# Block with gated convolution, RWKV time mixing and gated feed-forward

A Trainium2 kernel in Tile, and a series of changes to it. Each change is traced through the code, then its result is given.

The kernel normalises and modulates the input in `head`, then forms the input, output and feed-forward projections on TensorE from `float32r` high and low parts, three matmuls per product in `mm3`. `stream` runs weight units through two `ws` buffers and, after each of a unit's eight steps, advances generator lanes that carry the RWKV scan, its preparation, the convolution and the modulation vectors. The PSUM tiles come from the pools `ps` (tag `acc`) and `bg` (tags `ee`, `gg`, `g2`, `yy`, `fp`), and the branch results are spilled to the DRAM tile `mix`. After the `rp` block, the output projection and the feed-forward add into `x1`, and a final normalisation writes the result. Waits come from tracked tile accesses, and a tile that reuses a slot waits until every accessor of the earlier tile is done.

## The inputs

The reference program's inputs, by name, type and shape:

~~~text
x: float32 [1, 512, 2048]
c: float32 [1, 2048]
w_ada: float32 [1, 2048, 12288]
b_ada: float32 [1, 12288]
norm1_g: float32 [1, 2048]
w_in: float32 [1, 2048, 5568]
tshift_mu: float32 [1, 3520]
conv_w: float32 [1, 31, 1024]
conv_b: float32 [1, 1024]
conv_gn_g: float32 [1, 1024]
conv_gn_b: float32 [1, 1024]
w0: float32 [1, 1024]
w_w2: float32 [1, 96, 1024]
a0: float32 [1, 1024]
a_w2: float32 [1, 96, 1024]
g_w2: float32 [1, 256, 1024]
k_k: float32 [1, 1024]
k_a: float32 [1, 1024]
r_k: float32 [1, 16, 64]
lnx_g: float32 [1, 1024]
lnx_b: float32 [1, 1024]
w_out: float32 [1, 2048, 2048]
norm2_g: float32 [1, 2048]
w_ff1: float32 [1, 2048, 5632]
w_ff3: float32 [1, 2048, 5632]
w_ff2: float32 [1, 5632, 2048]
norm_f_g: float32 [2048]
~~~

## The kernel

This version passes the check below.

~~~python
import math
from contextlib import ExitStack
import concourse.bass as bass
import concourse.tile as tile
from concourse import mybir
from concourse._compat import with_exitstack
F32 = mybir.dt.float32
F32R = mybir.dt.float32r
AF = mybir.ActivationFunctionType
ALU = mybir.AluOpType
AX = mybir.AxisListType
PSUM = bass.MemoryType.PSUM
DRAM = bass.MemoryType.DRAM
P = 128
T = 512
D = 2048
KB = D // P
NT = T // P
CW = 1024
NB = CW // P
C = 64
NC = T // C
DFF = 5632
NF = DFF // P
TAPS = 31
RWKV0 = 2 * CW
LORA0 = RWKV0 + 3 * CW
LORA = 448
DECAY = math.exp(-0.5)
LN_SCALE = 2.0 ** 16
class Block:
    def __init__(self, ctx, tc, ins, out):
        self.ctx, self.tc, self.nc = ctx, tc, tc.nc
        self.i = ins
        self.out = out
        e = ctx.enter_context
        self.const = e(tc.tile_pool(name="const", bufs=1))
        self.act = e(tc.tile_pool(name="act", bufs=1))
        self.ps = e(tc.tile_pool(name="ps", bufs=1, space=PSUM))
        self.dram = e(tc.tile_pool(name="spill", bufs=1, space=DRAM))
    def acc(self):
        return self.ps.tile([P, 512], F32, name="acc", bufs=3)
    def row_acc(self):
        if self.rowp is not None:
            return self.rowp.tile([P, 512], F32, name="row", bufs=5)
        self.nrow += 1
        return self.gg() if self.nrow % 4 == 0 else self.acc()
    def aux(self):
        return self.bg.tile([P, 512], F32, name="ee", bufs=1)
    def gg(self):
        return self.bg.tile([P, 512], F32, name="gg", bufs=1)
    def g2(self):
        return self.bg.tile([P, 512], F32, name="g2", bufs=1)
    def mm(self, out, lhsT, rhs, start, stop):
        self.nc.tensor.matmul(out, lhsT=lhsT, rhs=rhs, start=start, stop=stop, skip_group_check=True)
    def mm3(self, out, wh, wl, xh, xl, start, stop):
        self.mm(out, wh, xh, start, False)
        self.mm(out, wh, xl, False, False)
        self.mm(out, wl, xh, False, stop)
    def split(self, hi, lo, x):
        self.nc.scalar.copy(out=hi, in_=x)
        self.nc.vector.tensor_tensor(out=lo, in0=x, in1=hi.bitcast(F32), op=ALU.subtract)
    def setup(self):
        nc, cp = self.nc, self.const
        g = nc.gpsimd
        self.table, self.last_fn = None, None
        self.ones = cp.tile([P, P], F32, name="ones")
        g.memset(self.ones, 1.0)
        self.ident = cp.tile([P, P], F32, name="ident")
        g.memset(self.ident, 0.0)
        g.affine_select(out=self.ident, in_=self.ident, pattern=[[-1, P]], compare_op=ALU.not_equal,
                        fill=1.0, base=0, channel_multiplier=1)
        self.cols_head()
        self.bo = cp.tile([P, P], F32, name="bo")
        g.memset(self.bo, 0.0)
        g.memset(self.bo[0:64, 0:64], 1.0)
        g.memset(self.bo[64:128, 64:128], 1.0)
        self.cen = cp.tile([P, P], F32, name="cen")
        nc.vector.scalar_tensor_tensor(out=self.cen, in0=self.bo, scalar=-1.0 / 64, in1=self.ident,
                                       op0=ALU.mult, op1=ALU.add)
        self.gm = cp.tile([P, 2, C], F32, name="gm")
        g.memset(self.gm, 1.0)
        for h in range(2):
            for q in range(2):
                g.affine_select(out=self.gm[h * 64:(h + 1) * 64, q], in_=self.gm[h * 64:(h + 1) * 64, q],
                                pattern=[[1, C]], compare_op=ALU.is_ge if q else ALU.is_gt,
                                fill=0.0, base=0, channel_multiplier=-1)
        self.bd = cp.tile([P, 4, 16], F32, name="bd")
        g.memset(self.bd, 1.0)
        for h in range(2):
            v = self.bd[h * 64:(h + 1) * 64]
            g.affine_select(out=v, in_=v, pattern=[[-16, 4], [0, 16]], compare_op=ALU.is_ge,
                            fill=0.0, base=0, channel_multiplier=1)
            g.affine_select(out=v, in_=v, pattern=[[16, 4], [0, 16]], compare_op=ALU.is_ge,
                            fill=0.0, base=15, channel_multiplier=-1)
        self.m16 = cp.tile([P, 4, 16], F32, name="m16")
        g.memset(self.m16, 0.0)
        g.tensor_copy(out=self.m16[:, 1], in_=self.bd[:, 0])
        g.tensor_copy(out=self.m16[:, 3], in_=self.bd[:, 2])
        self.rmask = cp.tile([P, NC, C], F32, name="rmask")
        g.memset(self.rmask, 1.0)
        g.memset(self.rmask[:, :, 0:1], 0.0)
        self.bias = cp.tile([P, 8], F32, name="bias")
        for j, v in enumerate((1e-24 * LN_SCALE, -1e-24, 0.5 * math.log(LN_SCALE), 64e-5, 1e-5, 1e-6)):
            g.memset(self.bias[:, j:j + 1], v)
        self.cols_rest()
    def columns(self, name, parts):
        nc = self.nc
        rows = self.act.tile([P, P], F32, name="rows", bufs=1)
        nc.gpsimd.memset(rows, 0.0)
        at, where = 0, {}
        for dst, ap in parts:
            n, w = ap.shape
            nc.sync.dma_start(out=rows[at:at + n, 0:w], in_=ap)
            where[dst] = (at, n)
            at += n
        pt = self.aux()
        nc.tensor.transpose(out=pt[:, 0:P], in_=rows, identity=self.ident)
        cols = self.const.tile([P, P], F32, name=name)
        nc.vector.tensor_copy(out=cols, in_=pt[:, 0:P])
        return {k: cols[:, a:a + n] for k, (a, n) in where.items()}
    def cols_head(self):
        i = self.i
        r = lambda ap: ap.rearrange("a (n p) -> (a n) p", p=P)
        self.col = {}
        self.col.update(self.columns("colA", [
            ("c", r(i["c"])), ("b_ada", r(i["b_ada"])), ("norm1_g", r(i["norm1_g"]))]))
        sc = self.const.tile([P, KB], F32, name="sc")
        self.fn(sc, self.col["c"], AF.Silu)
        self.sc = sc
    def cols_rest(self):
        i, nc = self.i, self.nc
        r = lambda ap: ap.rearrange("a (n p) -> (a n) p", p=P)
        mu = i["tshift_mu"]
        lo = 3 * CW
        parts = [("mu", r(mu[:, 0:lo])), ("mu_w", mu[:, lo:lo + 96]), ("mu_a", mu[:, lo + 96:lo + 192]),
                 ("mu_g", r(mu[:, lo + 192:lo + 448]))]
        for n in ("norm2_g", "conv_b", "conv_gn_g", "conv_gn_b", "w0", "a0", "k_k", "k_a", "lnx_g", "lnx_b"):
            parts.append((n, r(i[n])))
        parts.append(("r_k", i["r_k"].rearrange("a (n two) p -> (a n) (two p)", two=2)))
        self.col.update(self.columns("colB", parts))
        cw = i["conv_w"].rearrange("a t (n p) -> (a t n) p", p=P)
        half = 16 * NB
        a = self.columns("colC", [("w", cw[0:half])])["w"]
        b = self.columns("colD", [("w", cw[half:])])["w"]
        self.tap = lambda t, n: (a if t < 16 else b)[:, (t % 16) * NB + n:(t % 16) * NB + n + 1]
        nmu = 28
        at = self.col["mu"]
        om = self.const.tile([P, 28], F32, name="om")
        for k, s, n in (("mu", 0, 24), ("mu_w", 24, 1), ("mu_a", 25, 1), ("mu_g", 26, 2)):
            nc.vector.tensor_scalar(out=om[:, s:s + n], in0=self.col[k], scalar1=-1.0, scalar2=1.0,
                                    op0=ALU.mult, op1=ALU.add)
            self.col["om" + k[2:]] = om[:, s:s + n]
        oka = self.const.tile([P, NB], F32, name="oka")
        nc.vector.tensor_scalar(out=oka, in0=self.col["k_a"], scalar1=-1.0, scalar2=1.0,
                                op0=ALU.mult, op1=ALU.add)
        self.col["ok_a"] = oka
    SETS = {AF.Exp: "exp_and_others", AF.Ln: "natural_log",
            AF.Sigmoid: "sigmoid_and_others", AF.Tanh: "sigmoid_and_others",
            AF.Silu: "silu_and_others", AF.Sqrt: "sqrt_and_others"}
    def fn(self, out, in_, func, **kw):
        name = self.SETS[func]
        nc, tc = self.nc, self.tc
        with ExitStack() as st:
            if self.last_fn is not None:
                st.enter_context(tc.issue_after(self.last_fn))
            if name != self.table:
                self.last_fn = nc.scalar.preload_act_table_set(name).ins
                self.table = name
            with tc.issue_after(self.last_fn):
                self.last_fn = nc.scalar.activation(out=out, in_=in_, func=func, **kw).ins
    def col_unit(self, w, col, xh, xl, done):
        u = {}
        def load(ws):
            self.nc.sync.dma_start(out=ws.rearrange("p (k c) -> p k c", c=P),
                                   in_=w[:, col:col + P].rearrange("(k p) c -> p k c", p=P))
        def step(j, hi, lo):
            if j == 0:
                u["acc"] = self.acc()
            for k in (2 * j, 2 * j + 1):
                a = slice((k % 4) * P, (k % 4 + 1) * P)
                self.mm3(u["acc"], hi[k // 4][:, a], lo[k // 4][:, a], xh[k], xl[k], k == 0, k == KB - 1)
            if j == 7:
                done(u["acc"])
        return load, step
    def row_unit(self, w, k0, cc, xh, xl, accs, first, last, done=None):
        def load(ws):
            self.nc.sync.dma_start(out=ws.rearrange("p (k c) -> p k c", c=512),
                                   in_=w[k0 * P:(k0 + 4) * P, cc * 512:(cc + 1) * 512].rearrange("(k p) c -> p k c", p=P))
        def step(j, hi, lo):
            if j == 0 and first:
                accs.extend(self.row_acc() for _ in range(NT))
            k = j // 2
            for t in (2 * (j % 2), 2 * (j % 2) + 1):
                ts = slice(t * P, (t + 1) * P)
                self.mm3(accs[t], xh[k][:, ts], xl[k][:, ts], hi[k], lo[k], first and k == 0, last and k == 3)
                if last and k == 3 and done:
                    done(t, accs[t])
        return load, step
    def stream(self, units, lanes):
        pend = []
        def fetch():
            u = next(units, None)
            if u is None:
                return
            ws = self.w.tile([P, D], F32, name="ws", bufs=2)
            u[0](ws)
            pend.append([u[1], ws, [], []])
        def split(p, q):
            h = self.w.tile([P, 512], F32R, name="wh", bufs=5)
            l = self.w.tile([P, 512], F32R, name="wl", bufs=5)
            self.split(h, l, p[1][:, q * 512:(q + 1) * 512])
            p[2].append(h)
            p[3].append(l)
        for _ in range(2):
            fetch()
        for q in range(4):
            split(pend[0], q)
        while pend:
            cur = pend.pop(0)
            fetch()
            for j in range(8):
                cur[0](j, cur[2], cur[3])
                if pend and j % 2 == 1:
                    split(pend[0], j // 2)
                for l in lanes:
                    next(l, None)
    def shift(self, out, ps, mu, om):
        n = out.shape[0]
        self.nc.scalar.activation(out=out, in_=ps[0:n], func=AF.Identity, scale=om[0:n])
        self.nc.vector.scalar_tensor_tensor(out=out[:, 1:T], in0=ps[0:n, 0:T - 1], scalar=mu[0:n],
                                            in1=out[:, 1:T], op0=ALU.mult, op1=ALU.add)
    def xh_tile(self):
        return self.act.tile([P, T], F32R, name="xh", bufs=KB)
    def xl_tile(self):
        return self.act.tile([P, T], F32R, name="xl", bufs=KB)
    def rstd_tokens(self, ss, out):
        nc = self.nc
        self.fn(out, ss, AF.Sqrt, scale=1.0 / D, bias=self.bias[:, 5:6])
        nc.vector.reciprocal(out=out, in_=out)
        t = self.const.tile(list(out.shape), F32, name="newton", bufs=2)
        nc.vector.tensor_scalar(out=t, in0=ss, scalar1=-0.5 / D, scalar2=-0.5e-6, op0=ALU.mult, op1=ALU.add)
        nc.vector.tensor_tensor(out=t, in0=t, in1=out, op=ALU.mult)
        nc.vector.tensor_tensor(out=t, in0=t, in1=out, op=ALU.mult)
        nc.vector.scalar_tensor_tensor(out=out, in0=t, scalar=1.5, in1=out, op0=ALU.add, op1=ALU.mult)
    def rstd_rows(self, pool, x, junk):
        nc = self.nc
        ss = pool.tile([P, 4], F32, name="ss", bufs=4)
        for j in range(2):
            nc.scalar.activation(out=junk[j], in_=x[:, j * 1024:(j + 1) * 1024], func=AF.Square,
                                 accum_out=ss[:, j:j + 1])
        nc.vector.tensor_tensor(out=ss[:, 2:3], in0=ss[:, 0:1], in1=ss[:, 1:2], op=ALU.add)
        self.rstd_tokens(ss[:, 2:3], ss[:, 3:4])
        return ss[:, 3:4]
    def head(self):
        nc, i = self.nc, self.i
        v = nc.vector
        b_ada = self.col["b_ada"]
        G = 2
        W = G * P
        NW = LORA + 3 * P
        starts = [0, 96, 192, 320, LORA, LORA + P, LORA + 2 * P]
        with self.tc.tile_pool(name="head", bufs=1) as hp:
            big = lambda: hp.tile([P, D], F32, name="wa", bufs=7)
            load = {}
            def loads(g):
                for part in (1, 0):
                    for half in range(2):
                        wa = big()
                        c0 = part * D + g * W
                        nc.sync.dma_start(out=wa.rearrange("p (k c) -> p k c", c=W),
                                          in_=i["w_ada"][0, half * 1024:(half + 1) * 1024, c0:c0 + W]
                                          .rearrange("(k p) c -> p k c", p=P))
                        load[g, part, half] = wa
            def loads_in(g):
                wi = hp.tile([P, G, NW], F32, name="wi", bufs=2)
                rows = i["w_in"][0, g * W:(g + 1) * W, :].rearrange("(k p) c -> p k c", p=P)
                nc.sync.dma_start(out=wi[:, :, 0:LORA], in_=rows[:, :, LORA0:LORA0 + LORA])
                for a in range(3):
                    c0 = RWKV0 + a * CW
                    nc.sync.dma_start(out=wi[:, :, LORA + a * P:LORA + (a + 1) * P], in_=rows[:, :, c0:c0 + P])
                load[g] = wi
            xs = [big() for _ in range(NT)]
            for t in range(NT):
                nc.sync.dma_start(out=xs[t], in_=i["x"][0, t * P:(t + 1) * P, :])
            loads(0)
            loads_in(0)
            ss = hp.tile([P, NT, 4], F32, name="ss")
            sq = hp.tile([P, NT], F32, name="sq")
            rs = hp.tile([P, NT], F32, name="rs")
            for t in range(NT):
                for j in range(4):
                    nc.scalar.activation(out=self.acc(), in_=xs[t][:, j * 512:(j + 1) * 512],
                                         func=AF.Square, accum_out=ss[:, t, j:j + 1])
            v.tensor_reduce(out=sq, in_=ss, axis=AX.X, op=ALU.add)
            self.rstd_tokens(sq, rs)
            for t in range(NT):
                v.tensor_scalar(out=xs[t], in0=xs[t], scalar1=rs[:, t:t + 1], scalar2=None, op0=ALU.mult)
            xn = []
            for k in range(KB):
                pt = self.acc()
                for t in range(NT):
                    nc.tensor.transpose(out=pt[:, t * P:(t + 1) * P], in_=xs[t][:, k * P:(k + 1) * P],
                                        identity=self.ident)
                xk = hp.tile([P, T], F32, name="xn", bufs=KB)
                (nc.scalar.copy if k % 2 else v.tensor_copy)(out=xk, in_=pt)
                xn.append(xk)
            scp = hp.tile([P, KB, 32], F32, name="scp")
            nc.gpsimd.memset(scp, 0.0)
            v.tensor_copy(out=scp[:, :, 0:1], in_=self.sc[:, :].rearrange("p (k o) -> p k o", o=1))
            bsc = hp.tile([P, KB], F32, name="bsc")
            v.tensor_scalar(out=bsc, in0=b_ada[:, KB:2 * KB], scalar1=1.0, scalar2=None, op0=ALU.add)
            accs = [self.acc() for _ in range(3)] + [self.bg.tile([P, 512], F32, name=n, bufs=1)
                                                     for n in ("yy", "fp", "ee", "g2")]
            self.xh, self.xl = [], []
            def mods(g):
                mod = self.gg()
                sh = hp.tile([P, W], F32, name="sh", bufs=2)
                for r in range(KB):
                    q = r % 4
                    a = slice((r % 8) * W, (r % 8 + 1) * W)
                    self.mm(mod[q * 32:(q + 1) * 32, 0:W], scp[:, r, :], load[g, 1, r // 8][:, a], r < 4, r >= 12)
                    if r == 0:
                        v.tensor_scalar(out=sh, in0=load[g, 0, 0][:, a], scalar1=self.sc[:, 0:1], scalar2=None,
                                        op0=ALU.mult)
                    else:
                        v.scalar_tensor_tensor(out=sh, in0=load[g, 0, r // 8][:, a], scalar=self.sc[:, r:r + 1],
                                               in1=sh, op0=ALU.mult, op1=ALU.add)
                md = hp.tile([P, W], F32, name="md", bufs=2)
                nc.scalar.copy(out=md, in_=mod[:, 0:W])
                return sh, md
            def make_h(g, sh, md):
                col = self.gg()
                for j in range(G):
                    self.mm(col[:, j:j + 1], sh[:, j * P:(j + 1) * P], self.ones[:, 0:1], True, True)
                    self.mm(col[:, G + j:G + j + 1], md[:, j * P:(j + 1) * P], self.ones[:, 0:1], True, True)
                s1 = hp.tile([P, 2 * G], F32, name="s1", bufs=2)
                ks = slice(g * G, (g + 1) * G)
                v.tensor_tensor(out=s1[:, 0:G], in0=col[:, 0:G], in1=b_ada[:, ks], op=ALU.add)
                v.tensor_tensor(out=s1[:, G:], in0=col[:, G:2 * G], in1=bsc[:, ks], op=ALU.add)
                v.tensor_tensor(out=s1[:, G:], in0=s1[:, G:], in1=self.col["norm1_g"][:, ks], op=ALU.mult)
                for j in range(G):
                    k = g * G + j
                    v.tensor_scalar(out=xn[k], in0=xn[k], scalar1=s1[:, G + j:G + j + 1], scalar2=s1[:, j:j + 1],
                                    op0=ALU.mult, op1=ALU.add)
                    h, l = self.xh_tile(), self.xl_tile()
                    self.split(h, l, xn[k])
                    self.xh.append(h)
                    self.xl.append(l)
            def weights(g):
                out = []
                for j in range(G):
                    wh = hp.tile([P, NW], F32R, name="wih", bufs=2)
                    wl = hp.tile([P, NW], F32R, name="wil", bufs=2)
                    self.split(wh, wl, load[g][:, j])
                    out.append((wh, wl))
                return out
            def main(g, ws):
                for j in range(G):
                    k = g * G + j
                    wh, wl = ws[j]
                    for a, s in zip(accs, starts):
                        self.mm3(a, wh[:, s:s + P], wl[:, s:s + P], self.xh[k], self.xl[k], k == 0, k == KB - 1)
            NG = KB // G
            m = mods(0)
            for g in range(NG):
                if g + 1 < NG:
                    loads(g + 1)
                    loads_in(g + 1)
                make_h(g, *m)
                ws = weights(g)
                if g + 1 < NG:
                    m = mods(g + 1)
                main(g, ws)
            self.lora(accs[:4])
        return accs[4:]
    def lora(self, ps):
        nc, c = self.nc, self.col
        cp = self.const
        self.th = cp.tile([P, T], F32, name="th")
        self.xa = cp.tile([P, T], F32, name="xa")
        self.sg = [cp.tile([P, T], F32, name=f"sg{j}") for j in range(2)]
        self.shift(self.th[0:96], ps[0], c["mu_w"], c["om_w"])
        self.fn(self.th[0:96], self.th[0:96], AF.Tanh)
        self.shift(self.xa[0:96], ps[1], c["mu_a"], c["om_a"])
        for j in range(2):
            self.shift(self.sg[j], ps[2 + j], c["mu_g"][:, j:j + 1], c["om_g"][:, j:j + 1])
            self.fn(self.sg[j], self.sg[j], AF.Sigmoid)
    def rwkv_in(self, b, name, ps):
        c, k = self.col, "rkv".index(name)
        t = self.rp.tile([P, T], F32, name=name, bufs=2 if name == "v" else 1)
        self.shift(t, ps, c["mu"][:, 8 * k + b:8 * k + b + 1], c["om"][:, 8 * k + b:8 * k + b + 1])
        self.rkv[name] = t
    def tmp(self):
        return self.rp.tile([P, T], F32, name="e", bufs=3)
    def rwkv_pre(self, b):
        nc, c, i, rp = self.nc, self.col, self.i, self.rp
        s, v, pe, g = nc.scalar, nc.vector, nc.tensor, nc.gpsimd
        r, k, vv = (self.rkv[n] for n in "rkv")
        one = lambda n: c[n][:, b:b + 1]
        cs = slice(b * P, (b + 1) * P)
        ch = lambda t: t.rearrange("p (n c) -> p n c", c=C)
        A, B = slice(0, 64), slice(64, 128)
        l1 = rp.tile([P, 2, P], F32, name="l1")
        nc.sync.dma_start(out=l1[0:96, 0], in_=i["w_w2"][0, :, cs])
        nc.sync.dma_start(out=l1[0:96, 1], in_=i["a_w2"][0, :, cs])
        l2 = rp.tile([P, 2, P], F32, name="l2", bufs=2)
        nc.sync.dma_start(out=l2, in_=i["g_w2"][0, :, cs].rearrange("(k p) c -> p k c", p=P))
        yield
        za = self.aux()
        self.mm(za, l1[0:96, 1], self.xa[0:96], True, True)
        a = rp.tile([P, T], F32, name="a")
        self.fn(a, za, AF.Sigmoid, bias=one("a0"))
        sq = self.tmp()
        s.activation(out=sq, in_=k, func=AF.Square, scale=one("k_k"))
        yield
        zw = self.aux()
        self.mm(zw, l1[0:96, 0], self.th[0:96], True, True)
        dl = self.tmp()
        self.fn(dl, zw, AF.Sigmoid, bias=one("w0"))
        yield
        L = self.tmp()
        v.tensor_tensor_scan(out=L, data0=self.rmask.rearrange("p n c -> p (n c)"), data1=dl, initial=0.0,
                             op0=ALU.mult, op1=ALU.add)
        ssq = self.aux()
        self.mm(ssq, self.bo, sq, True, True)
        yield
        pe_ = rp.tile([P, NC, C + 1], F32, name="pe_", bufs=2)
        g.memset(pe_[:, :, 0:1], 1.0)
        self.fn(pe_[:, :, 1:C + 1], ch(L), AF.Exp, scale=-DECAY)
        pi = rp.tile([P, T], F32, name="pi")
        self.fn(pi, L, AF.Exp, scale=DECAY)
        yield
        rn = self.tmp()
        s.activation(out=rn, in_=ssq, func=AF.Relu, bias=self.bias[:, 1:2])
        self.fn(rn, rn, AF.Ln, scale=LN_SCALE, bias=self.bias[:, 0:1])
        self.fn(rn, rn, AF.Exp, scale=-0.5, bias=self.bias[:, 2:3])
        yield
        kn = rp.tile([P, T], F32, name="kn")
        v.scalar_tensor_tensor(out=kn, in0=k, scalar=one("k_k"), in1=rn, op0=ALU.mult, op1=ALU.mult)
        ar = rp.tile([P, NC, 2, C], F32, name="ar", bufs=2)
        bk = rp.tile([P, NC, 3, C], F32, name="bk")
        v.scalar_tensor_tensor(out=ar[:, :, 0], in0=ch(kn), scalar=-1.0, in1=pe_[:, :, 0:C],
                               op0=ALU.mult, op1=ALU.mult)
        yield
        v.tensor_tensor(out=kn, in0=kn, in1=a, op=ALU.mult)
        v.tensor_tensor(out=bk[:, :, 0], in0=ch(kn), in1=ch(pi), op=ALU.mult)
        s.copy(out=bk[64:P, :, 2], in_=bk[64:P, :, 0])
        yield
        mp = ch(self.gg())
        for n in range(NC):
            self.mm(mp[A, n], bk[A, n, 0], ar[A, n, 0], True, True)
            self.mm(mp[B, n], bk[B, n, 0], ar[B, n, 0], True, True)
            if n == NC // 2 - 1:
                yield
        M = rp.tile([P, NC, C], F32, name="M")
        mask = lambda q: self.gm[:, q:q + 1].broadcast_to([P, NC, C])
        v.tensor_tensor(out=M, in0=mp, in1=mask(0), op=ALU.mult)
        X = {}
        inv = self.inverse(M, X)
        next(inv)
        yield
        s.activation(out=a, in_=a, func=AF.Identity, scale=one("k_a"), bias=c["ok_a"][:, b:b + 1])
        v.tensor_tensor(out=k, in0=k, in1=a, op=ALU.mult)
        yield
        v.tensor_tensor(out=bk[:, :, 1], in0=ch(k), in1=ch(pi), op=ALU.mult)
        v.tensor_tensor(out=ar[:, :, 1], in0=ch(r), in1=pe_[:, :, 1:C + 1], op=ALU.mult)
        yield
        v.scalar_tensor_tensor(out=r, in0=r, scalar=one("r_k"), in1=k, op0=ALU.mult, op1=ALU.mult)
        bon = self.aux()
        self.mm(bon, self.bo, r, True, True)
        yield
        bv = rp.tile([P, T], F32, name="bv", bufs=2)
        v.tensor_tensor(out=bv, in0=vv, in1=bon, op=ALU.mult)
        yield
        for _ in inv:
            yield
        self.scans.append((b, vv, ar, bk, pe_, bv, l2, X["x"]))
    def inverse(self, M, res):
        nc, rp = self.nc, self.rp
        g, v, s = nc.gpsimd, nc.vector, nc.scalar
        A, B = slice(0, 64), slice(64, 128)
        ch = lambda t: t.rearrange("p (n c) -> p n c", c=C)
        q4 = lambda t: t.rearrange("p n (q i) -> p n q i", i=16)
        mb = lambda m: m.rearrange("p (o q) i -> p o (q i)", o=1).broadcast_to([P, NC, C])
        w64 = lambda: rp.tile([P, NC, C], F32, name="w64", bufs=2)
        w = w64()
        g.tensor_tensor(out=w, in0=M, in1=mb(self.bd), op=ALU.mult)
        dg = rp.tile([P, NC, 16], F32, name="dg")
        w4 = q4(w)
        g.tensor_tensor(out=dg, in0=w4[:, :, 0], in1=w4[:, :, 1], op=ALU.add)
        g.tensor_tensor(out=dg, in0=dg, in1=w4[:, :, 2], op=ALU.add)
        g.tensor_tensor(out=dg, in0=dg, in1=w4[:, :, 3], op=ALU.add)
        lane = rp.tile([64, 16, 16], F32, name="lane")
        d0 = self.dram.tile([NC, P, 16], F32, name="d0", bufs=2)
        g.dma_start(out=d0.rearrange("n p i -> p n i"), in_=dg)
        g.dma_start(out=lane.rearrange("l s i -> l (s i)"),
                    in_=d0.rearrange("n (a s) i -> (n a) (s i)", s=16))
        r16 = w64()
        g.tensor_tensor(out=r16, in0=M, in1=mb(self.m16), op=ALU.mult)
        x = rp.tile([64, 16, 16], F32, name="xl16")
        g.memset(x, 0.0)
        g.memset(x.rearrange("l c i -> l (c i)")[:, 0:256:17], 1.0)
        tmp = rp.tile([64, 16, 16], F32, name="tmp16")
        yield
        for i in range(1, 16):
            v.tensor_tensor(out=tmp[:, 0:i, 0:i], in0=x[:, 0:i, 0:i],
                            in1=lane[:, 0:i, i:i + 1].rearrange("l s o -> l o s").broadcast_to([64, i, i]),
                            op=ALU.mult)
            v.tensor_reduce(out=x[:, 0:i, i:i + 1], in_=tmp[:, 0:i, 0:i], axis=AX.X, op=ALU.add)
            if i % 3 == 0:
                yield
        xt = rp.tile([64, 16, 16], F32, name="tmp16")
        s.copy(out=xt, in_=x.rearrange("l c i -> l i c"))
        out = []
        for src, nm, nb in ((x, "D16", 2), (xt, "T16", 1)):
            d = rp.tile([P, NC, 16], F32, name="dd")
            d1 = self.dram.tile([NC, P, 16], F32, name=nm + "d", bufs=2)
            g.dma_start(out=d1.rearrange("n (a s) i -> (n a) (s i)", s=16), in_=src.rearrange("l s i -> l (s i)"))
            g.dma_start(out=d, in_=d1.rearrange("n p i -> p n i"))
            full = rp.tile([P, NC, 4, 16], F32, name=nm, bufs=nb)
            out.append((full, d))
            yield
        yield
        yield
        for full, d in out:
            g.tensor_tensor(out=full, in0=d.rearrange("p n (o i) -> p n o i", o=1).broadcast_to([P, NC, 4, 16]),
                            in1=self.bd.rearrange("p (o q) i -> p o q i", o=1).broadcast_to([P, NC, 4, 16]),
                            op=ALU.mult)
            yield
        yield
        yield
        d16, t16 = (f.rearrange("p n q i -> p n (q i)") for f, _ in out)
        def prod(lhsT, rhs):
            p = ch(self.gg())
            for n in range(NC):
                for h in (A, B):
                    self.mm(p[h, n], lhsT[h, n], rhs[h, n], True, True)
            return p
        w1 = w64()
        wp = prod(r16, t16)
        s.copy(out=w1, in_=wp)
        yield
        tp = prod(d16, w1)
        v.tensor_tensor(out=t16, in0=t16, in1=tp, op=ALU.add)
        yield
        dp = prod(w1, d16)
        v.tensor_tensor(out=d16, in0=d16, in1=dp, op=ALU.add)
        yield
        p = ch(self.gg())
        w2 = rp.tile([P, NC, 32], F32, name="w32")
        for n in range(NC):
            for h in (0, 64):
                lo, hi = slice(h, h + 32), slice(h + 32, h + 64)
                self.mm(p[hi, n, 0:32], M[lo, n, 32:64], t16[lo, n, 0:32], True, True)
        for h in (0, 64):
            hi = slice(h + 32, h + 64)
            (s.copy if h else v.tensor_copy)(out=w2[hi], in_=p[hi, :, 0:32])
        yield
        for n in range(NC):
            for h in (0, 64):
                lo, hi = slice(h, h + 32), slice(h + 32, h + 64)
                self.mm(p[lo, n, 32:64], w2[hi, n], d16[hi, n, 32:64], True, True)
        for h in (0, 64):
            lo = slice(h, h + 32)
            (s.copy if h else v.tensor_copy)(out=d16[lo, :, 32:64], in_=p[lo, :, 32:64])
        res["x"] = d16
        yield
    def rwkv_scan(self, b, vv, ar, bk, pe_, bv, l2, X):
        nc, c, rp = self.nc, self.col, self.rp
        s, v, pe = nc.scalar, nc.vector, nc.tensor
        one = lambda n: c[n][:, b:b + 1]
        ch = lambda t: t.rearrange("p (n c) -> p n c", c=C)
        f = lambda t: t.rearrange("p a c -> p (a c)")
        A, B = slice(0, 64), slice(64, 128)
        mask = lambda q: self.gm[:, q:q + 1].broadcast_to([P, NC, C])
        UV = rp.tile([P, NC, 2, C], F32, name="UV")
        vp = ch(self.g2())
        for n in range(NC):
            tk = slice(n * C, (n + 1) * C)
            self.mm(vp[B, n], vv[A, tk], self.cen[A, A], True, True)
            self.mm(vp[A, n], vv[B, tk], self.cen[B, B], True, True)
        s.copy(out=UV[B, :, 0], in_=vp[B])
        s.copy(out=UV[A, :, 1], in_=vp[A])
        yield
        N = self.tmp()
        npp = ch(self.g2())
        for n in range(NC):
            self.mm(npp[B, n], bk[A, n, 1], ar[A, n, 0], True, True)
            self.mm(npp[A, n], bk[B, n, 1], ar[B, n, 0], True, True)
        v.tensor_tensor(out=ch(N), in0=npp, in1=mask(0), op=ALU.mult)
        N = ch(N)
        yield
        bkT = rp.tile([P, 2, NC, C], F32, name="bkT")
        for h, (hs, k0) in enumerate(((A, 0), (B, 1))):
            tp = ch(self.g2())
            for n in range(NC):
                pe.transpose(out=tp[:, n], in_=f(bk[hs, n, k0:k0 + 2]), identity=self.ident[hs, hs])
            s.copy(out=bkT[:, h], in_=tp)
            yield
        Q = rp.tile([P, 2, NC, C], F32, name="Q")
        for h, (hs, top, bot) in enumerate(((A, 0, 1), (B, 1, 0))):
            qp = ch(self.g2())
            for n in range(NC):
                self.mm(qp[A, n], bk[hs, n, top], ar[hs, n, 1], True, True)
                self.mm(qp[B, n], bk[hs, n, bot], ar[hs, n, 1], True, True)
            v.tensor_tensor(out=Q[:, h], in0=qp, in1=mask(1), op=ALU.mult)
            yield
        nvp = ch(self.g2())
        for n in range(NC):
            self.mm(nvp[A, n], N[B, n], UV[B, n, 0], True, True)
            self.mm(nvp[B, n], N[A, n], UV[A, n, 1], True, True)
        NV = rp.tile([P, NC, C], F32, name="NV")
        s.copy(out=NV, in_=nvp)
        yield
        Y = self.bg.tile([P, 512], F32, name="yy", bufs=1)
        S = None
        for n in range(NC):
            fp = self.bg.tile([P, 512], F32, name="fp", bufs=1)
            if S is None:
                F = NV[:, n]
            else:
                self.mm(fp[A, 0:C], ar[A, n, 0], S[A], True, True)
                self.mm(fp[B, 0:C], ar[B, n, 0], S[B], True, True)
                F = rp.tile([P, C], F32, name="F", bufs=2)
                v.tensor_tensor(out=F, in0=fp[:, 0:C], in1=NV[:, n], op=ALU.add)
            yield
            self.mm(fp[A, C:2 * C], X[A, n], F[A], True, True)
            self.mm(fp[B, C:2 * C], X[B, n], F[B], True, True)
            v.tensor_copy(out=UV[A, n, 0], in_=fp[A, C:2 * C])
            s.copy(out=UV[B, n, 1], in_=fp[B, C:2 * C])
            tk = slice(n * C, (n + 1) * C)
            if S is not None:
                self.mm(Y[A, tk], S[A], ar[A, n, 1], True, False)
                self.mm(Y[B, tk], S[B], ar[B, n, 1], True, False)
            yield
            if n < NC - 1:
                self.mm(fp[A, 2 * C:3 * C], bkT[:, 0, n], UV[:, n, 0], True, True)
                self.mm(fp[B, 2 * C:3 * C], bkT[:, 1, n], UV[:, n, 1], True, True)
                Sn = rp.tile([P, C], F32, name="S", bufs=2)
                pc = pe_[:, n, C:C + 1]
                if S is None:
                    v.tensor_scalar(out=Sn, in0=fp[:, 2 * C:3 * C], scalar1=pc, scalar2=None, op0=ALU.mult)
                else:
                    v.scalar_tensor_tensor(out=Sn, in0=fp[:, 2 * C:3 * C], scalar=pc, in1=Sp,
                                           op0=ALU.mult, op1=ALU.add)
            self.mm(Y[A, tk], UV[:, n, 0], Q[:, 0, n], S is None, True)
            self.mm(Y[B, tk], UV[:, n, 1], Q[:, 1, n], S is None, True)
            if n < NC - 1:
                S = Sn
                if n < NC - 2:
                    Sp = rp.tile([P, C], F32, name="Sp", bufs=2)
                    s.activation(out=Sp, in_=S, func=AF.Identity, scale=pe_[:, n + 1, C:C + 1])
            yield
        y2 = self.tmp()
        s.activation(out=y2, in_=Y, func=AF.Square)
        yield
        var = self.aux()
        self.mm(var, self.bo, y2, True, True)
        self.fn(y2, var, AF.Ln, scale=1.0 / 64, bias=self.bias[:, 3:4])
        self.fn(y2, y2, AF.Exp, scale=-0.5)
        yield
        o = self.tmp()
        v.scalar_tensor_tensor(out=o, in0=Y, scalar=one("lnx_g"), in1=y2, op0=ALU.mult, op1=ALU.mult)
        v.scalar_tensor_tensor(out=o, in0=o, scalar=one("lnx_b"), in1=bv, op0=ALU.add, op1=ALU.add)
        gp = self.aux()
        for j in range(2):
            self.mm(gp, l2[:, j], self.sg[j], j == 0, j == 1)
        yield
        v.tensor_tensor(out=o, in0=o, in1=gp, op=ALU.mult)
        nc.sync.dma_start(out=self.mix[NB + b], in_=o)
        yield
    def conv_val(self, b, ps):
        self.cval = ps
    def conv_gate(self, b, ps):
        nc, rp = self.nc, self.rp
        sg = self.tmp()
        self.fn(sg, ps, AF.Sigmoid)
        u = rp.tile([P, TAPS - 1 + T], F32, name="cu")
        nc.gpsimd.memset(u[:, 0:TAPS - 1], 0.0)
        nc.vector.tensor_tensor(out=u[:, TAPS - 1:], in0=self.cval, in1=sg, op=ALU.mult)
        self.convs.append((b, u))
    def conv(self, b, u):
        nc, c, rp = self.nc, self.col, self.rp
        s, v = nc.scalar, nc.vector
        one = lambda n: c[n][:, b:b + 1]
        y = [rp.tile([P, T], F32, name=f"cy{j}") for j in range(2)]
        v.tensor_scalar(out=y[0], in0=u[:, 0:T], scalar1=self.tap(0, b), scalar2=one("conv_b"),
                        op0=ALU.mult, op1=ALU.add)
        v.tensor_scalar(out=y[1], in0=u[:, 1:1 + T], scalar1=self.tap(1, b), scalar2=None, op0=ALU.mult)
        for t in range(2, TAPS):
            v.scalar_tensor_tensor(out=y[t % 2], in0=u[:, t:t + T], scalar=self.tap(t, b), in1=y[t % 2],
                                   op0=ALU.mult, op1=ALU.add)
            if t % 2:
                yield
        v.tensor_tensor(out=y[0], in0=y[0], in1=y[1], op=ALU.add)
        yield
        yc = self.aux()
        self.mm(yc, self.cen, y[0], True, True)
        yield
        s.copy(out=y[0], in_=yc)
        s.activation(out=y[1], in_=y[0], func=AF.Square)
        yield
        var = self.aux()
        self.mm(var, self.bo, y[1], True, True)
        self.fn(y[1], var, AF.Ln, scale=1.0 / 64, bias=self.bias[:, 4:5])
        self.fn(y[1], y[1], AF.Exp, scale=-0.5)
        yield
        o = self.tmp()
        v.scalar_tensor_tensor(out=o, in0=y[0], scalar=one("conv_gn_g"), in1=y[1], op0=ALU.mult, op1=ALU.mult)
        self.fn(o, o, AF.Silu, bias=one("conv_gn_b"))
        nc.sync.dma_start(out=self.mix[b], in_=o)
        yield
    def ada(self, part, cc, pool):
        nc = self.nc
        c0 = part * D + cc * 512
        acc = pool.tile([P, 512], F32, name="ada")
        nc.gpsimd.memset(acc, 0.0)
        nc.sync.dma_start(out=acc[0:1], in_=self.i["b_ada"][0:1, c0:c0 + 512])
        def load(r):
            wa = self.w.tile([P, 512], F32, name="wa", bufs=3)
            nc.sync.dma_start(out=wa, in_=self.i["w_ada"][0, r * P:(r + 1) * P, c0:c0 + 512])
            return wa
        was = [load(0), load(1)]
        yield
        yield
        for r in range(KB):
            if r + 2 < KB:
                was.append(load(r + 2))
            nc.vector.scalar_tensor_tensor(out=acc, in0=was[r], scalar=self.sc[:, r:r + 1],
                                           in1=acc, op0=ALU.mult, op1=ALU.add)
            yield
        yield
        yield
        self.acc_ada = acc
    def ada_rows(self, part, cc, out, pool, psum):
        yield from self.ada(part, cc, pool)
        p = psum()
        self.mm(p, self.ones, self.acc_ada, True, True)
        self.nc.scalar.copy(out=out[:, cc * 512:(cc + 1) * 512], in_=p)
    def ada_cols(self, part, cc, out, pool, psum):
        yield from self.ada(part, cc, pool)
        p = psum()
        for j in range(4):
            self.mm(p[:, j:j + 1], self.acc_ada[:, j * P:(j + 1) * P], self.ones[:, 0:1], True, True)
        self.nc.vector.tensor_copy(out=out[:, cc * 4:(cc + 1) * 4], in_=p[:, 0:4])
    def lane(self, queue, fn):
        while True:
            if queue:
                yield from fn(*queue.pop(0))
            else:
                yield
    def add_row(self, x1, rows, cc, pool):
        a = slice(cc * 512, (cc + 1) * 512)
        v = self.nc.vector
        def done(t, acc):
            tm = pool.tile([P, 512], F32, name="tm", bufs=3)
            v.tensor_tensor(out=tm, in0=acc, in1=rows[:, a], op=ALU.mult)
            v.tensor_tensor(out=x1[t][:, a], in0=x1[t][:, a], in1=tm, op=ALU.add)
        return done
    def run(self):
        nc, i, tc = self.nc, self.i, self.tc
        self.nrow, self.rowp = 0, None
        self.mix = self.dram.tile([KB, P, T], F32, name="mix")
        bgs = ExitStack()
        self.bg = bgs.enter_context(tc.tile_pool(name="bg", bufs=1, space=PSUM))
        self.setup()
        s2 = self.const.tile([P, KB], F32, name="s2")
        sh2 = self.const.tile([P, KB], F32, name="sh2")
        first = self.head()
        self.w = self.ctx.enter_context(tc.tile_pool(name="w", bufs=1))
        with tc.tile_pool(name="rp", bufs=1) as rp:
            self.rp = rp
            self.rkv = {}
            self.pres, self.scans, self.convs = [], [], []
            for n, ps in zip("rkv", first):
                self.rwkv_in(0, n, ps)
            self.pres.append((0,))
            w_in = i["w_in"][0]
            def unit(kind, b):
                base = {"r": RWKV0, "k": RWKV0 + CW, "v": RWKV0 + 2 * CW, "val": 0, "gate": CW}[kind] + b * P
                def done(ps):
                    if kind in "rkv":
                        self.rwkv_in(b, kind, ps)
                        if kind == "r":
                            self.pres.append((b,))
                    elif kind == "val":
                        self.conv_val(b, ps)
                    else:
                        self.conv_gate(b, ps)
                return self.col_unit(w_in, base, self.xh, self.xl, done)
            adas = [(3 + b // 4, b % 4, (sh2, s2)[b // 4], rp, self.aux) for b in range(8)]
            order = []
            for b in range(1, NB):
                if b > 1:
                    order += [("val", b - 2), ("gate", b - 2)]
                order += [("k", b), ("v", b), ("r", b)]
            order += [("val", 6), ("gate", 6), ("val", 7), ("gate", 7)]
            lanes = [self.lane(q, fn) for q, fn in ((self.scans, lambda *a: self.rwkv_scan(*a)),
                                                    (self.pres, self.rwkv_pre), (self.convs, self.conv),
                                                    (adas, self.ada_cols))]
            self.stream((unit(*o) for o in order), lanes)
            while any((self.scans, self.pres, self.convs, adas)):
                for l in lanes:
                    next(l)
            for _ in range(60):
                for l in lanes:
                    next(l)
        nc.vector.scalar_tensor_tensor(out=s2, in0=s2, scalar=1.0, in1=self.col["norm2_g"], op0=ALU.add, op1=ALU.mult)
        ff = self.ctx.enter_context(tc.tile_pool(name="ff", bufs=1))
        x1 = []
        for t in range(NT):
            xt = ff.tile([P, D], F32, name="x1", bufs=NT)
            nc.sync.dma_start(out=xt, in_=i["x"][0, t * P:(t + 1) * P, :])
            x1.append(xt)
        rows = ff.tile([P, D], F32, name="rows", bufs=1)
        mh, ml = {}, {}
        for k in range(KB):
            m = ff.tile([P, T], F32, name="tm", bufs=3)
            nc.sync.dma_start(out=m, in_=self.mix[k])
            mh[k], ml[k] = self.xh_tile(), self.xl_tile()
            self.split(mh[k], ml[k], m)
        def out_units():
            for cc in range(4):
                accs = []
                for n, k4 in enumerate(range(0, KB, 4)):
                    yield self.row_unit(i["w_out"][0], k4, cc, [mh[k] for k in range(k4, k4 + 4)],
                                        [ml[k] for k in range(k4, k4 + 4)], accs, n == 0, n == 3,
                                        self.add_row(x1, rows, cc, ff))
        def g1():
            for cc in range(4):
                yield from self.ada_rows(2, cc, rows, ff, self.aux)
        g1 = g1()
        self.stream(out_units(), [g1])
        xn = []
        for t in range(NT):
            xt = [ff.tile([P, D // 2], F32, name="hid", bufs=8) for _ in range(2)]
            rs = self.rstd_rows(ff, x1[t], xt)
            for j in range(2):
                nc.vector.tensor_scalar(out=xt[j], in0=x1[t][:, j * 1024:(j + 1) * 1024], scalar1=rs,
                                        scalar2=None, op0=ALU.mult)
            xn.append(xt)
        xh, xl = [], []
        for k in range(KB):
            pt = self.acc()
            for t in range(NT):
                nc.tensor.transpose(out=pt[:, t * P:(t + 1) * P], in_=xn[t][k // 8][:, (k % 8) * P:(k % 8 + 1) * P],
                                    identity=self.ident)
            h, l = self.xh_tile(), self.xl_tile()
            tm = ff.tile([P, T], F32, name="tm", bufs=3)
            nc.vector.tensor_scalar(out=tm, in0=pt, scalar1=s2[:, k:k + 1], scalar2=sh2[:, k:k + 1],
                                    op0=ALU.mult, op1=ALU.add)
            self.split(h, l, tm)
            xh.append(h)
            xl.append(l)
        def g2():
            for cc in range(4):
                yield from self.ada_rows(5, cc, rows, ff, self.aux)
        def ff_units():
            f0 = 0
            while f0 < NF:
                n = min(8, NF - f0)
                hh, hl = [], []
                for f in range(f0, f0 + n):
                    def d1(ps):
                        self.sl = ff.tile([P, T], F32, name="tm", bufs=3)
                        self.fn(self.sl, ps, AF.Silu)
                    def d3(ps):
                        nc.vector.tensor_tensor(out=self.sl, in0=self.sl, in1=ps, op=ALU.mult)
                        hd = ff.tile([P, 2, T], F32R, name="hid", bufs=8)
                        self.split(hd[:, 0], hd[:, 1], self.sl)
                        hh.append(hd[:, 0])
                        hl.append(hd[:, 1])
                    yield self.col_unit(i["w_ff1"][0], f * P, xh, xl, d1)
                    yield self.col_unit(i["w_ff3"][0], f * P, xh, xl, d3)
                for cc in range(4):
                    accs = []
                    for k4 in range(0, n, 4):
                        yield self.row_unit(i["w_ff2"][0], f0 + k4, cc, LateList(hh, k4), LateList(hl, k4), accs,
                                            k4 == 0, k4 + 4 == n, self.add_row(x1, rows, cc, ff))
                f0 += n
        self.stream(ff_units(), [g2()])
        nc.sync.dma_start(out=rows, in_=i["norm_f_g"].rearrange("(o d) -> o d", o=1).broadcast_to([P, D]))
        for t in range(NT):
            jk = [ff.tile([P, D // 2], F32, name="hid", bufs=8) for _ in range(2)]
            rs = self.rstd_rows(ff, x1[t], jk)
            nc.vector.scalar_tensor_tensor(out=x1[t], in0=x1[t], scalar=rs, in1=rows, op0=ALU.mult, op1=ALU.mult)
            nc.sync.dma_start(out=self.out[0, t * P:(t + 1) * P, :], in_=x1[t])
        bgs.close()
class LateList:
    def __init__(self, items, start):
        self.items, self.start = items, start
    def __getitem__(self, k):
        return self.items[self.start + k]
@with_exitstack
def block_kernel(ctx: ExitStack, tc: tile.TileContext, ins: dict, out: bass.AP):
    Block(ctx, tc, ins, out).run()
_INS = ["x", "c", "w_ada", "b_ada", "norm1_g", "w_in", "tshift_mu", "conv_w", "conv_b", "conv_gn_g",
        "conv_gn_b", "w0", "w_w2", "a0", "a_w2", "g_w2", "k_k", "k_a", "r_k", "lnx_g", "lnx_b", "w_out",
        "norm2_g", "w_ff1", "w_ff3", "w_ff2", "norm_f_g"]
def kernel(**inputs):
    import numpy as _np
    import concourse.bacc as _bacc
    import concourse.tile as _tile
    from concourse import mybir as _mybir
    from concourse.bass_utils import run_bass_kernel_spmd as _run
    nc = _bacc.Bacc("TRN2", target_bir_lowering=False, num_devices=1)
    arrays, args = {}, {}
    for name in _INS:
        a = _np.ascontiguousarray(inputs[name])
        arrays[f"in_{name}_dram"] = a
        args[name] = nc.dram_tensor(f"in_{name}_dram", a.shape, _mybir.dt.from_np(a.dtype), kind="ExternalInput").ap()
    out = nc.dram_tensor("out_0_dram", (1, T, D), F32, kind="ExternalOutput").ap()
    with _tile.TileContext(nc) as tc:
        block_kernel(tc, args, out)
    r = _run(nc, [arrays], core_ids=[0])
    return r.results[0]["out_0_dram"]
~~~

## The check

Each version is built for the chip and then run in the instruction-level simulator with its race detector on. The run must end, and the outputs must be finite and agree with the reference within bounds. A version can fail by a data race (a PSUM bank conflict among them), a semaphore race, a deadlock, NaN or inf, wrong values, a read of memory that it has not written, or a refusal by the build. The simulator fills memory that was never written with NaN and refuses most reads of bytes that still belong to an earlier tile. Tile gives a tile its slot at its first write; tiles of one tag take their slots in the order in which the code first writes them, while other ready work may be reordered; a deadlock over slots is found when the kernel is built.

## Change 1, to the kernel above

~~~diff
--- before.py
+++ after.py
@@ -493,15 +493,15 @@
         g.tensor_tensor(out=dg, in0=dg, in1=w4[:, :, 3], op=ALU.add)
         lane = rp.tile([64, 16, 16], F32, name="lane")
         d0 = self.dram.tile([NC, P, 16], F32, name="d0", bufs=2)
-        g.dma_start(out=d0.rearrange("n p i -> p n i"), in_=dg)
-        g.dma_start(out=lane.rearrange("l s i -> l (s i)"),
+        nc.sync.dma_start(out=d0.rearrange("n p i -> p n i"), in_=dg)
+        nc.sync.dma_start(out=lane.rearrange("l s i -> l (s i)"),
                     in_=d0.rearrange("n (a s) i -> (n a) (s i)", s=16))
-        r16 = w64()
-        g.tensor_tensor(out=r16, in0=M, in1=mb(self.m16), op=ALU.mult)
         x = rp.tile([64, 16, 16], F32, name="xl16")
         g.memset(x, 0.0)
         g.memset(x.rearrange("l c i -> l (c i)")[:, 0:256:17], 1.0)
         tmp = rp.tile([64, 16, 16], F32, name="tmp16")
+        r16 = w64()
+        g.tensor_tensor(out=r16, in0=M, in1=mb(self.m16), op=ALU.mult)
         yield
         for i in range(1, 16):
             v.tensor_tensor(out=tmp[:, 0:i, 0:i], in0=x[:, 0:i, 0:i],
@@ -514,10 +514,10 @@
         s.copy(out=xt, in_=x.rearrange("l c i -> l i c"))
         out = []
         for src, nm, nb in ((x, "D16", 2), (xt, "T16", 1)):
-            d = rp.tile([P, NC, 16], F32, name="dd")
+            d = rp.tile([P, NC, 16], F32, name="dd", bufs=2)
             d1 = self.dram.tile([NC, P, 16], F32, name=nm + "d", bufs=2)
-            g.dma_start(out=d1.rearrange("n (a s) i -> (n a) (s i)", s=16), in_=src.rearrange("l s i -> l (s i)"))
-            g.dma_start(out=d, in_=d1.rearrange("n p i -> p n i"))
+            nc.sync.dma_start(out=d1.rearrange("n (a s) i -> (n a) (s i)", s=16), in_=src.rearrange("l s i -> l (s i)"))
+            nc.sync.dma_start(out=d, in_=d1.rearrange("n p i -> p n i"))
             full = rp.tile([P, NC, 4, 16], F32, name=nm, bufs=nb)
             out.append((full, d))
             yield
~~~

The change moves the spill transfers of `inverse` from the GPSIMD queue to the sync queue, allocates `r16` after `tmp`, and gives `dd` two buffers. Two things are to be checked: whether each read of `d0` and `d1` waits until the preceding write has landed, and whether the second `dd` buffer fits in SBUF beside the pools `const`, `act`, `w` and `rp`.

`d0` and `d1` are tiles of the pool `spill`. Each is written by one `nc.sync.dma_start` and read by the next. The Trainium skill, page "DMA: Bandwidth & Descriptors", says that sharing a queue does not order two DMAs and that the full completion count does. The read is a tracked read-after-write on the tile, so it waits for that count. This place holds.

Now the bytes per partition, with rows padded to 32 B. `const` takes 15.4375 KiB. `act` takes 0.5 for `rows` and 32 tiles of 2 KiB, together 64.5. `w` takes 16 for `ws`, 20 for `wh` and `wl`, and 6 for `wa`, together 42. These sum to 121.9375.

The tags of `rp` took 85.6875 KiB, and the second `dd` buffer adds 8 × 16 × 4 = 512 B, giving 86.1875. The total is 208.125 KiB. The Trainium skill, page "SBUF — State Buffer", gives 224 KiB less 16 KiB of descriptor scratch, 208. The pool `rp` does not fit and the build refuses it.

Verdict: the build refuses it.

Result: the version was refused by the build.

~~~text
ValueError: Not enough space for pool "rp" with 86.1875 kb per partition, max_allocated=0 in MemoryType.SB. There was 85.90625 kb per partition left
  Pool allocated at kernel.py:772
  line 915, in kernel: block_kernel(tc, args, out)
~~~

## Change 2, to the kernel above

~~~diff
--- before.py
+++ after.py
@@ -310,8 +310,8 @@
             v.tensor_copy(out=scp[:, :, 0:1], in_=self.sc[:, :].rearrange("p (k o) -> p k o", o=1))
             bsc = hp.tile([P, KB], F32, name="bsc")
             v.tensor_scalar(out=bsc, in0=b_ada[:, KB:2 * KB], scalar1=1.0, scalar2=None, op0=ALU.add)
-            accs = [self.acc() for _ in range(3)] + [self.bg.tile([P, 512], F32, name=n, bufs=1)
-                                                     for n in ("yy", "fp", "ee", "g2")]
+            accs = [self.acc() for _ in range(4)] + [self.bg.tile([P, 512], F32, name=n, bufs=1)
+                                                     for n in ("yy", "fp", "ee")]
             self.xh, self.xl = [], []
             def mods(g):
                 mod = self.gg()
@@ -521,8 +521,6 @@
             full = rp.tile([P, NC, 4, 16], F32, name=nm, bufs=nb)
             out.append((full, d))
             yield
-        yield
-        yield
         for full, d in out:
             g.tensor_tensor(out=full, in0=d.rearrange("p n (o i) -> p n o i", o=1).broadcast_to([P, NC, 4, 16]),
                             in1=self.bd.rearrange("p (o q) i -> p o q i", o=1).broadcast_to([P, NC, 4, 16]),
@@ -584,7 +582,7 @@
         s.copy(out=UV[A, :, 1], in_=vp[A])
         yield
         N = self.tmp()
-        npp = ch(self.g2())
+        npp = ch(self.gg())
         for n in range(NC):
             self.mm(npp[B, n], bk[A, n, 1], ar[A, n, 0], True, True)
             self.mm(npp[A, n], bk[B, n, 1], ar[B, n, 0], True, True)
@@ -593,14 +591,14 @@
         yield
         bkT = rp.tile([P, 2, NC, C], F32, name="bkT")
         for h, (hs, k0) in enumerate(((A, 0), (B, 1))):
-            tp = ch(self.g2())
+            tp = ch(self.gg())
             for n in range(NC):
                 pe.transpose(out=tp[:, n], in_=f(bk[hs, n, k0:k0 + 2]), identity=self.ident[hs, hs])
             s.copy(out=bkT[:, h], in_=tp)
             yield
         Q = rp.tile([P, 2, NC, C], F32, name="Q")
         for h, (hs, top, bot) in enumerate(((A, 0, 1), (B, 1, 0))):
-            qp = ch(self.g2())
+            qp = ch(self.gg())
             for n in range(NC):
                 self.mm(qp[A, n], bk[hs, n, top], ar[hs, n, 1], True, True)
                 self.mm(qp[B, n], bk[hs, n, bot], ar[hs, n, 1], True, True)
@@ -717,21 +715,12 @@
         acc = pool.tile([P, 512], F32, name="ada")
         nc.gpsimd.memset(acc, 0.0)
         nc.sync.dma_start(out=acc[0:1], in_=self.i["b_ada"][0:1, c0:c0 + 512])
-        def load(r):
-            wa = self.w.tile([P, 512], F32, name="wa", bufs=3)
+        for r in range(KB):
+            wa = self.w.tile([P, 512], F32, name="wa", bufs=2)
             nc.sync.dma_start(out=wa, in_=self.i["w_ada"][0, r * P:(r + 1) * P, c0:c0 + 512])
-            return wa
-        was = [load(0), load(1)]
-        yield
-        yield
-        for r in range(KB):
-            if r + 2 < KB:
-                was.append(load(r + 2))
-            nc.vector.scalar_tensor_tensor(out=acc, in0=was[r], scalar=self.sc[:, r:r + 1],
+            nc.vector.scalar_tensor_tensor(out=acc, in0=wa, scalar=self.sc[:, r:r + 1],
                                            in1=acc, op0=ALU.mult, op1=ALU.add)
             yield
-        yield
-        yield
         self.acc_ada = acc
     def ada_rows(self, part, cc, out, pool, psum):
         yield from self.ada(part, cc, pool)
@@ -760,7 +749,7 @@
         return done
     def run(self):
         nc, i, tc = self.nc, self.i, self.tc
-        self.nrow, self.rowp = 0, None
+        self.nrow, self.rowp = 3, None
         self.mix = self.dram.tile([KB, P, T], F32, name="mix")
         bgs = ExitStack()
         self.bg = bgs.enter_context(tc.tile_pool(name="bg", bufs=1, space=PSUM))
~~~

The change gives `head` a fourth `acc` tile in place of `g2`, moves three scan products to `gg`, shortens `inverse` and `ada`, and starts `nrow` at 3. Two things are to be checked: whether the `acc` tag has a slot for every accumulator that `main` keeps open at once, and whether `gg` tiles held across a `yield` are released without waiting on later `gg` tiles.

`accs = [self.acc() for _ in range(4)]` makes four tiles of tag `acc`, which has `bufs=3`. In `main`, `for a, s in zip(accs, starts)` writes all seven accumulators at `k` = 0 and repeats up to `k` = 15, so the four stay open together. `accs[0]` to `accs[2]` take the three slots, and the first product into `accs[3]` waits.

The three holders are read only by `shift` in `self.lora(accs[:4])`, after their products at `k` = 15. Those need later `wh` tiles, and `wih` has two slots, holding `k` = 0 and 1. The third `wh` waits until every reader of the `k` = 0 tile is done, and one reader is the blocked product into `accs[3]`. So `accs[3]` waits for `accs[0]`, which waits for later weights, which wait for `accs[3]`.

At the second place, `rwkv_pre` now yields 30 times: block 1's second `qp` and block 2's `mp` both fall in step 72, the scan lane first, so `bk` closes no ring there. The deadlock in `head` stands.

Verdict: it deadlocks.

Result: the version deadlocked.

~~~text
DeadlockException: Deadlock detected!
Tile acc_357 (needed by I-482, InstMatmult from kernel.py::55) is waiting for a slot of tag 'acc' (without tag= or offset=, a tile's tag is its name) of pool 'ps' (bufs=3); all of that tag's slots are held by acc_354, acc_355, acc_356.
Tile wih_547 (needed by I-549, InstTensorCopy from kernel.py::61) is waiting for a slot of tag 'wih' (without tag= or offset=, a tile's tag is its name) of pool 'head' (bufs=2); all of that tag's slots are held by wih_429, wih_433.
Tile wi_641 (needed by I-642, InstDMACopy from kernel.py::278) is waiting for a slot of tag 'wi' (without tag= or offset=, a tile's tag is its name) of pool 'head' (bufs=2); all of that tag's slots are held by wi_405, wi_523.
If the tiles on a line above must be live at the same time, raise bufs= for their tag or give some of them another tag.
[cut]
~~~

## Change 3, to the kernel above

~~~diff
--- before.py
+++ after.py
@@ -717,21 +717,12 @@
         acc = pool.tile([P, 512], F32, name="ada")
         nc.gpsimd.memset(acc, 0.0)
         nc.sync.dma_start(out=acc[0:1], in_=self.i["b_ada"][0:1, c0:c0 + 512])
-        def load(r):
-            wa = self.w.tile([P, 512], F32, name="wa", bufs=3)
+        for r in range(KB):
+            wa = self.w.tile([P, 512], F32, name="wa", bufs=2)
             nc.sync.dma_start(out=wa, in_=self.i["w_ada"][0, r * P:(r + 1) * P, c0:c0 + 512])
-            return wa
-        was = [load(0), load(1)]
-        yield
-        yield
-        for r in range(KB):
-            if r + 2 < KB:
-                was.append(load(r + 2))
-            nc.vector.scalar_tensor_tensor(out=acc, in0=was[r], scalar=self.sc[:, r:r + 1],
+            nc.vector.scalar_tensor_tensor(out=acc, in0=wa, scalar=self.sc[:, r:r + 1],
                                            in1=acc, op0=ALU.mult, op1=ALU.add)
             yield
-        yield
-        yield
         self.acc_ada = acc
     def ada_rows(self, part, cc, out, pool, psum):
         yield from self.ada(part, cc, pool)
@@ -760,7 +751,7 @@
         return done
     def run(self):
         nc, i, tc = self.nc, self.i, self.tc
-        self.nrow, self.rowp = 0, None
+        self.nrow, self.rowp = 3, None
         self.mix = self.dram.tile([KB, P, T], F32, name="mix")
         bgs = ExitStack()
         self.bg = bgs.enter_context(tc.tile_pool(name="bg", bufs=1, space=PSUM))
~~~

The change loads each `wa` tile in `ada` just before its use, with two buffers and fewer yields, and starts `nrow` at 3. Two things are to be checked: whether each `wa` slot is refilled only after its multiply-add has read it, and whether `row_acc`, now giving `gg` to the first tile of each group of four, always finds a slot that earlier work releases.

Each `wa` is written by one `nc.sync.dma_start` and read once, by the `nc.vector.scalar_tensor_tensor` below it. With `bufs=2` the third `wa` takes the first one's slot, released when that multiply-add is done. A multiply-add waits for its own load and for `acc` from the one before it, never for a later load. So every refill follows its read and no circle arises. `ada_cols` now reaches its `ee` tile at other steps, but that tile waits for `acc_ada` and for earlier `ee` tiles, never for later ones.

`row_acc` is called four at a time, so `nrow` runs 4 to 7, then 8 to 11: index 0 gets `gg` and indices 1 to 3 get the three `acc` slots. The `gg` tiles of `head`, `rwkv_pre` and `inverse` are all written and read before the first group. Between groups, `done` reads each accumulator and needs only `x1`, `rows[:, a]` and a `tm` slot, which earlier readers free. `ada` now yields 16 times, so `ada_rows` writes the blocks of `rows` at lane calls 17, 33, 49 and 65, ahead of their first reads at steps 31, 63, 95 and 127. In the feed-forward, 128 column steps come before the first such read. Every slot is freed by earlier work.

Verdict: it passes the check.

Result: the version passed the check.

## Change 4, to the kernel above

~~~diff
--- before.py
+++ after.py
@@ -39,12 +39,10 @@
         self.ps = e(tc.tile_pool(name="ps", bufs=1, space=PSUM))
         self.dram = e(tc.tile_pool(name="spill", bufs=1, space=DRAM))
     def acc(self):
-        return self.ps.tile([P, 512], F32, name="acc", bufs=3)
+        return self.ps.tile([P, 512], F32, name="acc", bufs=4)
     def row_acc(self):
-        if self.rowp is not None:
-            return self.rowp.tile([P, 512], F32, name="row", bufs=5)
-        self.nrow += 1
-        return self.gg() if self.nrow % 4 == 0 else self.acc()
+        self.nrow = (self.nrow + 1) % 8
+        return self.acc() if self.nrow < 4 or self.rowp is None else self.rowp.tile([P, 512], F32, name="row", bufs=4)
     def aux(self):
         return self.bg.tile([P, 512], F32, name="ee", bufs=1)
     def gg(self):
@@ -106,7 +104,8 @@
         self.cols_rest()
     def columns(self, name, parts):
         nc = self.nc
-        rows = self.act.tile([P, P], F32, name="rows", bufs=1)
+        tmp = ExitStack()
+        rows = tmp.enter_context(self.tc.tile_pool(name="rows", bufs=1)).tile([P, P], F32, name="rows")
         nc.gpsimd.memset(rows, 0.0)
         at, where = 0, {}
         for dst, ap in parts:
@@ -118,6 +117,7 @@
         nc.tensor.transpose(out=pt[:, 0:P], in_=rows, identity=self.ident)
         cols = self.const.tile([P, P], F32, name=name)
         nc.vector.tensor_copy(out=cols, in_=pt[:, 0:P])
+        tmp.close()
         return {k: cols[:, a:a + n] for k, (a, n) in where.items()}
     def cols_head(self):
         i = self.i
@@ -493,15 +493,15 @@
         g.tensor_tensor(out=dg, in0=dg, in1=w4[:, :, 3], op=ALU.add)
         lane = rp.tile([64, 16, 16], F32, name="lane")
         d0 = self.dram.tile([NC, P, 16], F32, name="d0", bufs=2)
-        g.dma_start(out=d0.rearrange("n p i -> p n i"), in_=dg)
-        g.dma_start(out=lane.rearrange("l s i -> l (s i)"),
+        nc.sync.dma_start(out=d0.rearrange("n p i -> p n i"), in_=dg)
+        nc.sync.dma_start(out=lane.rearrange("l s i -> l (s i)"),
                     in_=d0.rearrange("n (a s) i -> (n a) (s i)", s=16))
-        r16 = w64()
-        g.tensor_tensor(out=r16, in0=M, in1=mb(self.m16), op=ALU.mult)
         x = rp.tile([64, 16, 16], F32, name="xl16")
         g.memset(x, 0.0)
         g.memset(x.rearrange("l c i -> l (c i)")[:, 0:256:17], 1.0)
         tmp = rp.tile([64, 16, 16], F32, name="tmp16")
+        r16 = w64()
+        g.tensor_tensor(out=r16, in0=M, in1=mb(self.m16), op=ALU.mult)
         yield
         for i in range(1, 16):
             v.tensor_tensor(out=tmp[:, 0:i, 0:i], in0=x[:, 0:i, 0:i],
@@ -514,10 +514,10 @@
         s.copy(out=xt, in_=x.rearrange("l c i -> l i c"))
         out = []
         for src, nm, nb in ((x, "D16", 2), (xt, "T16", 1)):
-            d = rp.tile([P, NC, 16], F32, name="dd")
+            d = rp.tile([P, NC, 16], F32, name="dd", bufs=2)
             d1 = self.dram.tile([NC, P, 16], F32, name=nm + "d", bufs=2)
-            g.dma_start(out=d1.rearrange("n (a s) i -> (n a) (s i)", s=16), in_=src.rearrange("l s i -> l (s i)"))
-            g.dma_start(out=d, in_=d1.rearrange("n p i -> p n i"))
+            nc.sync.dma_start(out=d1.rearrange("n (a s) i -> (n a) (s i)", s=16), in_=src.rearrange("l s i -> l (s i)"))
+            nc.sync.dma_start(out=d, in_=d1.rearrange("n p i -> p n i"))
             full = rp.tile([P, NC, 4, 16], F32, name=nm, bufs=nb)
             out.append((full, d))
             yield
~~~

The change gives `acc` four buffers, rewrites `row_acc`, puts `rows` of `columns` in a temporary pool, moves the `inverse` spill transfers to the sync queue, and doubles `dd`. Two things are to be checked: whether the tags of `ps` and `bg` together fit in the PSUM banks, and whether the space of the closed `rows` pool is reused only after its transpose has read it.

The tiles of `ps` and `bg` are all `[P, 512]` F32, 2048 bytes per partition, and a PSUM bank is 2 KiB. `acc` now has `bufs=4`, so `ps` takes 4 banks. The pool `bg` keeps `ee` from `aux`, `gg`, `g2`, and the tiles named `yy` and `fp`, one buffer each: 5 banks. `row_acc` no longer calls `gg()`, yet `mods`, `rwkv_pre` and `inverse` do, so the tag remains. PSUM has 8 banks per partition, and 4 + 5 = 9. When `bg` is placed, `ps` has left 4 banks for a pool of 5, and the build refuses it.

At the second place, `columns` fills `rows` with a memset and DMAs, reads it in `nc.tensor.transpose`, copies `pt` to `cols`, and only then calls `tmp.close()`. A tile's release depends on all its accessors, so a later writer of those 512 bytes waits for the transpose. That place holds, and the PSUM count alone decides.

Verdict: the build refuses it.

Result: the version was refused by the build.

~~~text
ValueError: Not enough space for pool "bg" with 10 kb per partition, max_allocated=0 in MemoryType.PSUM. There was 4 banks left
  Pool allocated at kernel.py:766
  line 915, in kernel: block_kernel(tc, args, out)
~~~

## Change 5, to the kernel above

~~~diff
--- before.py
+++ after.py
@@ -106,7 +106,8 @@
         self.cols_rest()
     def columns(self, name, parts):
         nc = self.nc
-        rows = self.act.tile([P, P], F32, name="rows", bufs=1)
+        tmp = ExitStack()
+        rows = tmp.enter_context(self.tc.tile_pool(name="rows", bufs=1)).tile([P, P], F32, name="rows")
         nc.gpsimd.memset(rows, 0.0)
         at, where = 0, {}
         for dst, ap in parts:
@@ -118,6 +119,7 @@
         nc.tensor.transpose(out=pt[:, 0:P], in_=rows, identity=self.ident)
         cols = self.const.tile([P, P], F32, name=name)
         nc.vector.tensor_copy(out=cols, in_=pt[:, 0:P])
+        tmp.close()
         return {k: cols[:, a:a + n] for k, (a, n) in where.items()}
     def cols_head(self):
         i = self.i
@@ -502,6 +504,8 @@
         g.memset(x, 0.0)
         g.memset(x.rearrange("l c i -> l (c i)")[:, 0:256:17], 1.0)
         tmp = rp.tile([64, 16, 16], F32, name="tmp16")
+        r16 = w64()
+        g.tensor_tensor(out=r16, in0=M, in1=mb(self.m16), op=ALU.mult)
         yield
         for i in range(1, 16):
             v.tensor_tensor(out=tmp[:, 0:i, 0:i], in0=x[:, 0:i, 0:i],
@@ -514,10 +518,10 @@
         s.copy(out=xt, in_=x.rearrange("l c i -> l i c"))
         out = []
         for src, nm, nb in ((x, "D16", 2), (xt, "T16", 1)):
-            d = rp.tile([P, NC, 16], F32, name="dd")
+            d = rp.tile([P, NC, 16], F32, name="dd", bufs=2)
             d1 = self.dram.tile([NC, P, 16], F32, name=nm + "d", bufs=2)
-            g.dma_start(out=d1.rearrange("n (a s) i -> (n a) (s i)", s=16), in_=src.rearrange("l s i -> l (s i)"))
-            g.dma_start(out=d, in_=d1.rearrange("n p i -> p n i"))
+            nc.sync.dma_start(out=d1.rearrange("n (a s) i -> (n a) (s i)", s=16), in_=src.rearrange("l s i -> l (s i)"))
+            nc.sync.dma_start(out=d, in_=d1.rearrange("n p i -> p n i"))
             full = rp.tile([P, NC, 4, 16], F32, name=nm, bufs=nb)
             out.append((full, d))
             yield
~~~

The change puts `rows` of `columns` in a temporary pool, computes `r16` a second time in `inverse`, gives `dd` two buffers, and moves the `d1` transfers to the sync queue. Two things are to be checked: whether the two `w64` slots can serve `w`, both `r16` tiles and `w1` in turn, and whether SBUF holds the second `dd` buffer once the `rows` pool is closed.

The order of tag `w64` within one `inverse` is `w`, the first `r16`, the second `r16`, `w1`, over two slots. `w` is last read by the third addition into `dg`. The first `r16` is written and, once the name is rebound, never read, so its multiply is its only accessor. The second `r16` and `w1` thus take slots whose accessors all come earlier. The second `r16` holds the same product of `M` and `self.m16`. `prod(r16, t16)`, `prod(d16, w1)` and `prod(w1, d16)` read both tiles before the next block's `w`, so no circle forms.

In SBUF, `const` takes 15.4375 KiB, `act` without `rows` takes 64, `w` takes 42, and `rp` with two `dd` buffers of 512 B takes 86.1875. The total is 207.625, within the 208 left after the descriptor scratch. `tmp.close()` comes after the transpose of `rows`, and any later tile in that space waits for the accessors of `rows`. Each read of `d1` waits for its write's completion, whichever queue issues it.

Verdict: it passes the check.

Result: the version passed the check.
